# A change to a kernel

A Trainium2 kernel in Tile for eight cores. Each change is traced through the code before it is run; then its result is given, and at the end why.

## The inputs

From the reference program:

~~~python
D_MODEL = 1024
BATCH = 1
SEQ = 1024
DEPTH = 2
HEAD_DIM = 64
GROUP_WIDTH = D_MODEL // 4
MIX_WIDTH = 4 * GROUP_WIDTH
ML_HEADS = GROUP_WIDTH // HEAD_DIM
ML_CHUNK = 64
POOL_WINDOWS = (2, 4, 8, 16)
POOL_GROUPS = len(POOL_WINDOWS)
POOL_CH = GROUP_WIDTH // POOL_GROUPS
DIFF_HEADS = GROUP_WIDTH // HEAD_DIM
DIFF_QK_DIM = HEAD_DIM // 2
GQA_Q_HEADS = GROUP_WIDTH // HEAD_DIM
GQA_KV_HEADS = GQA_Q_HEADS // 2
GQA_GROUP = GQA_Q_HEADS // GQA_KV_HEADS
GRID_W = 64
ROPE_THETA = 10000.0
Q_BLOCK = 128
MEM_LEN = 256
CROSS_HEADS = 4
CROSS_HEAD_DIM = D_MODEL // CROSS_HEADS
D_FF = 256 * math.ceil(8 * D_MODEL / 3 / 256)
CONV_W = 3
EPS = 1e-6
IN_SIZES = (GROUP_WIDTH, GROUP_WIDTH, GROUP_WIDTH, GROUP_WIDTH, 4 * ML_HEADS,
            GROUP_WIDTH,
            DIFF_HEADS * 2 * DIFF_QK_DIM, DIFF_HEADS * 2 * DIFF_QK_DIM, DIFF_HEADS * HEAD_DIM,
            GQA_Q_HEADS * HEAD_DIM, GQA_KV_HEADS * HEAD_DIM, GQA_KV_HEADS * HEAD_DIM)
D_IN = sum(IN_SIZES)
~~~

The reference program's inputs, by name, type and shape, before any split over the cores:

~~~text
x: bfloat16 [1, 1024, 1024]
mem: bfloat16 [1, 256, 1024]
norm_mix: bfloat16 [2, 1024]
w_in: bfloat16 [2, 1024, 2576]
ml_bias_i: bfloat16 [2, 2, 4]
ml_bias_f: bfloat16 [2, 2, 4]
ml_norm: bfloat16 [2, 256]
pool_w: bfloat16 [2, 4, 64, 64]
pool_scale: bfloat16 [2, 256]
diff_qnorm: bfloat16 [2, 32]
diff_knorm: bfloat16 [2, 32]
diff_lambda: bfloat16 [2, 4, 32]
diff_subnorm: bfloat16 [2, 64]
gqa_qnorm: bfloat16 [2, 64]
gqa_knorm: bfloat16 [2, 64]
w_out: bfloat16 [2, 1024, 1024]
norm_cross: bfloat16 [2, 1024]
norm_mem: bfloat16 [2, 1024]
w_cq: bfloat16 [2, 1024, 1024]
w_ckv: bfloat16 [2, 1024, 2048]
cross_qnorm: bfloat16 [2, 256]
cross_knorm: bfloat16 [2, 256]
w_co: bfloat16 [2, 1024, 1024]
norm_ffn: bfloat16 [2, 1024]
w_ffn_in: bfloat16 [2, 1024, 5632]
ffn_conv: bfloat16 [2, 3, 2816]
ffn_conv_b: bfloat16 [2, 2816]
w_ffn_out: bfloat16 [2, 2816, 1024]
~~~

## The kernel

This version passes the check below. Parts that the changes do not touch are left out, as marked.

~~~python
import math
import numpy as np
import ml_dtypes
import concourse.bass as bass
from concourse import mybir
AF = mybir.ActivationFunctionType
OP = mybir.AluOpType
AX = mybir.AxisListType
BF = mybir.dt.bfloat16
F32 = mybir.dt.float32
HF = mybir.dt.float16
GROUPS = [list(range(8))]
ALL = ("core_a", "core_b", "hbm")
D = 1024
# ... lines 15 to 19 left out
NR = 3
# ... lines 21 to 26 left out
def _tables():
# ... lines 28 to 63 left out
    E = np.zeros((128, 4, 16), np.float32)
# ... lines 65 to 86 left out
def kernel(tc, ins, outs):
# ... lines 88 to 92 left out
    with tc.tile_pool(name="cst", bufs=1) as cst, \
            tc.tile_pool(name="wts", bufs=1) as wts, \
            tc.tile_pool(name="act", bufs=1) as act, \
            tc.tile_pool(name="wk", bufs=1) as wk, \
            tc.tile_pool(name="ps", bufs=1, space=bass.MemoryType.PSUM) as psp:
        def P_(tag):
            shp = {"big": [128, 1024], "mid": [128, 512]}[tag]
            return psp.tile(shp, F32, name="p_" + tag, tag=tag, bufs=3 if tag == "big" else 2)
        def PT():
            return psp.tile([128, 1024], HF, name="p_tp", tag="mid", bufs=2)
# ... lines 103 to 108 left out
        idh = cst.tile([128, 128], HF, name="idh")
        dma(out=idh[:], in_=t_ih[:, :])
        gmix = cst.tile([128, D], BF, name="gmix")
# ... lines 112 to 114 left out
        def win_load(l):
# ... lines 116 to 127 left out
            E = tl["e"]
            nc.sync.dma_start(out=E[:, :, 0:256], in_=w[:, :, 0:256])
            nc.sync.dma_start(out=E[:, :, 256:512], in_=w[:, :, 768:1024])
            F = tl["f"]
            nc.sync.dma_start(out=F[:], in_=w[:, :, 1040:1296])
            return A, B, C, Dq, E, F
# ... lines 134 to 156 left out
        mb = [wk.tile([128, D], BF, name="memraw", tag="e", bufs=4) for _ in range(2)]
# ... lines 158 to 160 left out
        for l in range(2):
            wkv.append(wts.tile([128, 8, 256], BF, name="wkv", tag=("r0", "r1")[l]))
            src = ins["w_ckv"][l].rearrange("(a p) n -> p a n", p=128)
            for j in range(2):
                dma(out=wkv[l][:, :, j * 128:(j + 1) * 128], in_=src[:, :, bass.ds(pid * 128 + j * 1024, 128)])
# ... lines 166 to 203 left out
        def late_cols():
            pt = psp.tile([128, 1024], BF, name="p_st", tag="mid", bufs=2)
            nc.tensor.transpose(pt[:, 0:128], stg[:], idb[:])
            nc.vector.tensor_copy(cols[:], pt[:, 0:128])
        def late_ccol():
            for l in range(2):
                pt = psp.tile([128, 1024], BF, name="p_st", tag="mid", bufs=2)
                nc.tensor.transpose(pt[:, 0:88], stc[l][:], idb[0:88, 0:88])
                nc.vector.tensor_copy(ccol[:, l, :], pt[:, 0:88])
        def col(nm, k):
            return cols[:, rows[nm] + k:rows[nm] + k + 1]
        def rsqrt(dst, src, scale):
            n = dst.shape[0]
            nc.scalar.activation(dst, src, AF.Ln, bias=epst[0:n, :], scale=scale)
# ... lines 218 to 227 stand in the diff
            nc.vector.tensor_scalar(h[:], x[:], rs[:], None, OP.mult)
            p = PT()
            for a in range(8):
                nc.tensor.transpose(p[:, a * 128:(a + 1) * 128], h[:, a * 128:(a + 1) * 128], idh[:])
# ... lines 232 to 237 left out
        def rope_gains(l):
            nc.vector.tensor_tensor(out=GC[:, l, :], in0=gb[:, l, :], in1=rope[:, 0:192], op=OP.mult)
            gv = gb[:, l, :].rearrange("p (a b c) -> p a b c", a=6, b=2)
            sv = rope[:, 192:384].rearrange("p (a b c) -> p a b c", a=6, b=2)
            ov = GS[:, l, :].rearrange("p (a b c) -> p a b c", a=6, b=2)
            for b in range(2):
                nc.vector.tensor_tensor(out=ov[:, :, b, :], in0=gv[:, :, 1 - b, :], in1=sv[:, :, b, :], op=OP.mult)
            for t in (GC, GS):
                nc.vector.tensor_scalar(t[:, l, 0:32], t[:, l, 0:32], 32.0 ** -0.5, None, OP.mult)
                nc.vector.tensor_scalar(t[:, l, 64:128], t[:, l, 64:128], 0.125, None, OP.mult)
        rope_gains(0)
        lam = cst.tile([128, 2], F32, name="lam")
        LAM0 = [0.8 - 0.6 * math.exp(-0.3 * l) for l in range(2)]
        def late_lam():
            lt = wk.tile([128, 4, 32], F32, name="lt", tag="xn", bufs=2)
            dv = dlm[:].rearrange("p l (a b d) -> p (l a) b d", a=2, b=2)
            nc.vector.tensor_tensor(out=lt[:], in0=dv[:, :, 0, :], in1=dv[:, :, 1, :], op=OP.mult)
            ls = wk.tile([128, 4], F32, name="ls")
            nc.vector.tensor_reduce(out=ls[:], in_=lt[:], axis=AX.X, op=OP.add)
            nc.scalar.activation(ls[:], ls[:], AF.Exp)
            lsv = ls[:].rearrange("p (l a) -> p l a", a=2)
            nc.vector.tensor_tensor(out=lam[:], in0=lsv[:, :, 0], in1=lsv[:, :, 1], op=OP.subtract)
            for l in range(2):
                nc.vector.tensor_scalar(lam[:, l:l + 1], lam[:, l:l + 1], LAM0[l], None, OP.add)
        biasf = cst.tile([128, 2, 16], F32, name="biasf")
        nc.vector.tensor_copy(biasf[:], smb[:])
        ksl = act.tile([128, 8, 64], HF, name="ksl")
        qsl = act.tile([128, 4, 256], HF, name="qsl")
        gksl = act.tile([128, 2, 128], HF, name="gksl")
        gqsl = act.tile([128, 4, 2, 128], HF, name="gqsl")
# ... lines 268 to 279 stand in the diff
        glF = act.tile([128, 2, 8], F32, name="glF")
        glB = act.tile([128, 2, 8], F32, name="glB")
        nc.gpsimd.memset(glF[:], 0.0)
# ... lines 283 to 285 left out
        def gather(dst, src, pat="R p f -> S p R f"):
            with tc.collective(replica_groups=GROUPS, shared_outs=[dst], sems=1) as cc:
                (recv,) = cc.sems
                inc = cc.remote_dma_broadcast_einops(dst, src, remote_sem=recv, repeat=pat)
                cc.wait_inc(recv, inc, acquire=[dst])
        def gather2(pairs):
            with tc.collective(replica_groups=GROUPS, shared_outs=[d for d, _ in pairs], sems=1) as cc:
                (recv,) = cc.sems
                inc = 0
                for d, sr in pairs:
                    inc += cc.remote_dma_broadcast_einops(d, sr, remote_sem=recv, repeat="R p f -> S p R f")
                cc.wait_inc(recv, inc, acquire=[d for d, _ in pairs])
        def alltoall(dst, src):
            with tc.collective(replica_groups=GROUPS, shared_outs=[dst], sems=1) as cc:
                (recv,) = cc.sems
                inc = cc.remote_dma_broadcast_einops(dst, src, remote_sem=recv, rearrange="R p S f -> S p R f")
                cc.wait_inc(recv, inc, acquire=[dst])
        def mm8(out, lhs, rhs):
            for a in range(8):
                nc.tensor.matmul(out, lhs(a), rhs(a), start=a == 0, stop=a == 7)
        paycs = [act.tile([128, 512], HF, name="payc", tag=f"payc{l}") for l in range(2)]
        def ckv_gather(l):
            t = act.tile([128, 8, 512], HF, name="ckv", tag="ckv")
            gather(t[:], paycs[l][:])
            return t
        def memory_kv():
            memT = wts.tile([128, 8, 256], HF, name="memT", tag="r2")
            for i in range(2):
                junk = wk.tile([128, D], HF, name="junk", tag="yT", bufs=2)
                ss = wk.tile([128, 1], F32, name="ss")
                nc.scalar.activation(junk[:], mb[i][:], AF.Square, accum_out=ss[:])
                rs = wk.tile([128, 1], F32, name="rs")
                rsqrt(rs[:], ss[:], 1.0 / D)
                mn = wk.tile([128, D], HF, name="mn", tag="hrow", bufs=2)
                nc.vector.tensor_scalar(mn[:], mb[i][:], rs[:], None, OP.mult)
                p = PT()
                for a in range(8):
                    nc.tensor.transpose(p[:, a * 128:(a + 1) * 128], mn[:, a * 128:(a + 1) * 128], idh[:])
                nc.vector.tensor_copy(memT[:, :, i * 128:(i + 1) * 128], p[:].rearrange("p (a t) -> p a t", a=8))
            kn = act.tile([128, 4, 256], F32, name="kn", tag="ckv")
            ssk = act.tile([128, 4], F32, name="ssk")
            for l in range(2):
                mt = act.tile([128, 8, 256], HF, name="mt", tag="ff3")
                r = rows["norm_mem"] + 8 * l
                (nc.gpsimd if l else nc.vector).tensor_tensor(out=mt[:], in0=memT[:], in1=cols[:, r:r + 8].unsqueeze(2).to_broadcast([128, 8, 256]), op=OP.mult)
                for i in range(2):
                    p = P_("mid")
                    mm8(p[:, 0:256], lambda a: mt[:, a, i * 128:(i + 1) * 128], lambda a: wkv[l][:, a, :])
                    nc.vector.tensor_copy(kn[:, l * 2 + i, :], p[:, 0:256])
                    jk = wk.tile([128, 256], HF, name="jk", tag="jk", bufs=2)
                    nc.scalar.activation(jk[:, 0:128], kn[:, l * 2 + i, 0:128], AF.Square, accum_out=ssk[:, l * 2 + i:l * 2 + i + 1])
            ssa = act.tile([128, 8, 4], F32, name="ssa")
            gather(ssa[:], ssk[:])
            sst = wk.tile([128, 4, 8], F32, name="sst")
            nc.vector.tensor_tensor(out=sst[:], in0=ssa[:].rearrange("p r j -> p j r"), in1=Pm.unsqueeze(1).to_broadcast([128, 4, 8]), op=OP.mult)
            rk = wk.tile([128, 4], F32, name="rk")
            nc.vector.tensor_reduce(out=rk[:], in_=sst[:], axis=AX.X, op=OP.add)
            rsqrt(rk[:], rk[:], 1.0 / 256)
            for l in range(2):
                payc = paycs[l]
                knb = wk.tile([128, 2, 128], HF, name="knb")
                p = PT()
                for i in range(2):
                    nc.vector.tensor_scalar(knb[:, i, :], kn[:, l * 2 + i, 0:128], rk[:, l * 2 + i:l * 2 + i + 1], None, OP.mult)
                    nc.tensor.transpose(p[:, i * 128:(i + 1) * 128], knb[:, i, :], idh[:])
                    nc.vector.tensor_copy(payc[:, 256 + i * 128:384 + i * 128], kn[:, l * 2 + i, 128:256])
                nc.vector.tensor_scalar(payc[:, 0:256], p[:, 0:256], col("kn", l), None, OP.mult)
        def norm_rope(parts, l):
            for src, n, wdt, off, dsts, lo in parts:
                G = n // wdt
                xn = wk.tile([128, 256], F32, name="xn", tag="xn", bufs=2)
                nc.scalar.activation(xn[:, 0:n], src, AF.Square)
                ss = wk.tile([128, 8], F32, name="qss", bufs=2)
                nc.vector.tensor_reduce(out=ss[:, 0:G], in_=xn[:, 0:n].rearrange("p (g w) -> p g w", g=G), axis=AX.X, op=OP.add)
                rsqrt(ss[:, 0:G], ss[:, 0:G], 1.0 / wdt)
                xv3 = xn[:, 0:n].rearrange("p (g w) -> p g w", g=G)
                nc.vector.tensor_tensor(out=xv3, in0=src.rearrange("p (g w) -> p g w", g=G), in1=ss[:, 0:G].unsqueeze(2).to_broadcast([128, G, wdt]), op=OP.mult)
                t1 = wk.tile([128, 256], F32, name="t1", tag="t1", bufs=2)
                t2 = wk.tile([128, 256], F32, name="t2", tag="t2", bufs=2)
                k = wdt // 32
                for kk in range(k):
                    xv = xn[:, 0:n].rearrange("p (g k b c) -> p g k b c", g=G, k=k, b=2)[:, :, kk]
                    tv = t2[:, 0:n].rearrange("p (g k b c) -> p g k b c", g=G, k=k, b=2)[:, :, kk]
                    for b in range(2):
                        o = off + kk * 32 + b * 16
                        nc.gpsimd.tensor_tensor(out=tv[:, :, b, :], in0=xv[:, :, 1 - b, :], in1=GS[:, l, o:o + 16].unsqueeze(1).to_broadcast([128, G, 16]), op=OP.mult)
                t1v = t1[:, 0:n].rearrange("p (g w) -> p g w", g=G)
                t2v = t2[:, 0:n].rearrange("p (g w) -> p g w", g=G)
                nc.vector.tensor_tensor(out=t1v, in0=xv3, in1=GC[:, l, off:off + wdt].unsqueeze(1).to_broadcast([128, G, wdt]), op=OP.mult)
                if lo is None and len(dsts) == 1:
                    nc.vector.tensor_tensor(out=dsts[0], in0=t1v, in1=t2v, op=OP.add)
                elif lo is None:
                    m = len(dsts)
                    for j in range(m):
                        a1 = t1[:, 0:n].rearrange("p (g m w) -> p g m w", m=m, w=wdt)[:, :, j, :]
                        a2 = t2[:, 0:n].rearrange("p (g m w) -> p g m w", m=m, w=wdt)[:, :, j, :]
                        nc.vector.tensor_tensor(out=dsts[j], in0=a1, in1=a2, op=OP.add)
                else:
                    nc.vector.tensor_tensor(out=t1v, in0=t1v, in1=t2v, op=OP.add)
                    nc.vector.tensor_copy(dsts[0], t1v)
                    nc.vector.tensor_tensor(out=lo, in0=t1v, in1=dsts[0], op=OP.subtract)
        ckv_next = [None]
        def layer(l, W):
            wA, wB, wC, wD, wE, wF = W
# ... lines 390 to 399 left out
            def ring_load(i):
                t = wts.tile([128, 8, 512], BF, name="ring", tag=RING[i])
                ring[i] = t
                if i < 11:
                    nc.sync.dma_start(out=t[:, :, 0:256], in_=wfi[:, :, i * 256:(i + 1) * 256])
                    nc.sync.dma_start(out=t[:, :, 256:512], in_=wfi[:, :, FF + i * 256:FF + (i + 1) * 256])
                else:
                    n, f0 = divmod(i - 11, 3)
# ... lines 408 to 425 stand in the diff
                p = PT()
                for a in range(8):
                    nc.tensor.transpose(p[:, a * 128:(a + 1) * 128], srcr[:, a * 128:(a + 1) * 128], idh[:])
                nc.vector.tensor_copy(dstT[:].rearrange("p a t -> p (a t)"), p[:])
            lhs = lambda a: hT[:, a, :]
            pAB = P_("big")
            pA, pB = pAB[:, 0:512], pAB[:, 512:1024]
            for a in range(8):
# ... lines 434 to 449 stand in the diff
            p = PT()
            kslf = ksl[:].rearrange("p a b -> p (a b)")
            for h in range(4):
                nc.tensor.transpose(p[:, h * 128:(h + 1) * 128], kslf[:, h * 128:(h + 1) * 128], idh[:])
            nc.scalar.copy(pay2[:, 0:512], p[:, 0:512])
# ... lines 455 to 471 stand in the diff
            nc.scalar.activation(ab[:], ab[:], AF.Exp, scale=-1.0)
            nc.scalar.activation(ab[:], ab[:], AF.Ln, bias=1.0)
            lf = wk.tile([128, 8], F32, name="lf")
            nc.vector.scalar_tensor_tensor(lf[:], lfp, 0.0, ab[:], OP.min, OP.subtract)
            nc.gpsimd.tensor_copy(glF[:, 0, 0:4], gl[:, 0, 0, :])
            nc.gpsimd.tensor_copy(glB[:, 0, 4:8], gl[:, 0, 1, :])
            nc.vector.tensor_copy(glF[:, 1, 0:4], lf[:, 0:4])
            nc.vector.tensor_copy(glB[:, 1, 4:8], lf[:, 4:8])
            pR = P_("mid")
# ... lines 481 to 485 left out
            nc.vector.tensor_tensor_scan(br[:], pR[0:8, 128:256], zer8[:], 0.0, OP.add, OP.add)
            ar = wk.tile([8, 2, 128], F32, name="ar", tag="sf")
            nc.vector.tensor_tensor(out=ar[:, 0, :], in0=pR[0:8, 0:128], in1=br[:], op=OP.subtract)
# ... lines 489 to 495 left out
            nc.scalar.activation(ar[:, 1, :], ar[:, 0, :], AF.Exp, bias=nA[:])
            def back(rowsrc, n, name):
                rv = wk.tile([8, n, 128], F32, name="rv", tag="rv")
                nc.vector.tensor_copy(rv[:], rowsrc[:, :, ::-1])
                pb = P_("mid")
# ... lines 501 to 511 left out
            nc.scalar.copy(vml[:, :, 0:64], pC[:, 256:512].rearrange("p (h e) -> p h e", h=4))
            kw = wk.tile([128, 4, 2, 64], HF, name="kw")
            nc.vector.tensor_tensor(out=kw[:], in0=kml[:].unsqueeze(2).to_broadcast([128, 4, 2, 64]), in1=aw[:, 1, :].rearrange("p (d h) -> p h d", d=2).unsqueeze(3).to_broadcast([128, 4, 2, 64]), op=OP.mult)
            pS = P_("mid")
            for h in range(4):
                nc.tensor.matmul(pS[:, h * 65:(h + 1) * 65], kw[:, h].rearrange("p d e -> p (d e)"), vml[:, h, :], start=True, stop=True)
            nc.scalar.copy(pay3[:, 0:260], pS[:, 0:260])
            dg = wk.tile([8, 2, 8], F32, name="dg")
            nc.vector.tensor_tensor(out=dg[:], in0=idf[0:8, 0:8].unsqueeze(1).to_broadcast([8, 2, 8]), in1=gA[:].unsqueeze(2).to_broadcast([8, 2, 8]), op=OP.mult)
            pG = P_("mid")
            nc.tensor.matmul(pG[:, 0:16], one8[:], dg[:].rearrange("p a b -> p (a b)"), start=True, stop=True)
            nc.vector.tensor_copy(pay3f[:, 146:162], pG[:, 0:16])
            pEF = P_("big")
            pEE, pF = pEF[:, 0:512], pEF[:, 512:768]
            mm8(pF, lhs, lambda a: wF[:, a, :])
            u = wk.tile([128, 256], HF, name="u")
            nc.scalar.copy(u[:], pF)
            pE = P_("mid")
            for g in range(4):
                nc.tensor.matmul(pE[(g % 2) * 64:(g % 2) * 64 + 64, (g // 2) * 16:(g // 2) * 16 + 16], u[:, g * 64:(g + 1) * 64], Aedge[:, g, :], start=True, stop=True)
            nc.vector.tensor_copy(pay3[:, 260:292], pE[:, 0:32])
# ... lines 533 to 545 stand in the diff
                nc.scalar.copy(qd[:, :, d, :], pEE[:, 0:256].rearrange("p (h e) -> p h e", h=4))
            og = wk.tile([128, 256], F32, name="og")
            nc.vector.tensor_scalar(og[:], pEE[:, 256:512], -80.0, None, OP.max)
# ... lines 549 to 565 stand in the diff
            kmf = kml[:].rearrange("p h e -> p (h e)")
            for j in range(2):
                nc.tensor.transpose(p[:, j * 128:(j + 1) * 128], kmf[:, j * 128:(j + 1) * 128], idh[:])
            for h in range(4):
                nc.tensor.transpose(p[:, 256 + h * 128:384 + h * 128], qd[:, h].rearrange("p d e -> p (d e)"), idh[:])
            nc.scalar.copy(kT[:].rearrange("p a b -> p (a b)"), p[:, 0:256])
            nc.scalar.copy(mqT[:].rearrange("p a b -> p (a b)"), p[:, 256:768])
            ncm = wk.tile([8, 128], F32, name="ncm")
            nc.vector.tensor_scalar(ncm[:], cml[:], -1.0, None, OP.mult)
            pM = P_("big")
# ... lines 576 to 578 left out
            arg = wk.tile([128, 8, 128], F32, name="arg", tag="a4")
            for hd in range(8):
                nc.vector.scalar_tensor_tensor(arg[:, hd, :], pM[:, hd * 128:(hd + 1) * 128], aw[:, 0, hd:hd + 1], maskneg[:, hd // 4, :], OP.add, OP.min)
            ex = wk.tile([128, 8, 128], HF, name="ex", tag="cv0", bufs=2)
            nc.scalar.activation(ex[:], arg[:], AF.Exp)
            pQ = P_("big")
# ... lines 585 to 589 left out
            wxv = wx[:].rearrange("p (d hh hp) t -> p hp d hh t", d=2, hh=2)
            exv = ex[:].rearrange("p (d hh hp) t -> p hp d hh t", d=2, hh=2)
            for hp_ in range(2):
                nc.vector.tensor_tensor(out=wxv[:, hp_], in0=pQ[:, hp_ * 512:hp_ * 512 + 256].rearrange("p (hh t) -> p hh t", hh=2).unsqueeze(1).to_broadcast([128, 2, 2, 128]), in1=exv[:, hp_], op=OP.mult)
            pI = P_("big")
            for hd in range(8):
                o = (hd // 4) * 512 + (hd % 4) * 65
# ... lines 597 to 672 stand in the diff
            G[3] = g_scores(3)
            g_out(2, *G[2])
            d_max(0)
            d_max(1)
# ... lines 677 to 682 stand in the diff
            nc.gpsimd.tensor_copy(aext[:, 0:8, :], gax[:, :, 8:16])
            gg = wk.tile([128, 8, 8], F32, name="gg")
            nc.gpsimd.tensor_copy(gg[:], gx.rearrange("p r h -> p h r"))
            nc.gpsimd.tensor_tensor(out=tmp[:].rearrange("p i h k -> p i (h k)"), in0=Tt.rearrange("p i h k -> p i (h k)"), in1=gg[:].rearrange("p h r -> p (h r)").unsqueeze(1).to_broadcast([128, 9, 64]), op=OP.mult)
            val = wk.tile([128, 9, 8], F32, name="val")
            nc.vector.tensor_reduce(out=val[:], in_=tmp[:], axis=AX.X, op=OP.add)
            nc.vector.tensor_tensor(out=val[:], in0=val[:], in1=aext[:], op=OP.add)
            nc.vector.tensor_tensor(out=val[:], in0=val[:], in1=Vm, op=OP.add)
            mp = wk.tile([128, 8], F32, name="mp")
            nc.vector.tensor_reduce(out=mp[:], in_=val[:].rearrange("p i h -> p h i"), axis=AX.X, op=OP.max)
            nc.vector.tensor_tensor(out=val[:], in0=val[:], in1=mp[:].unsqueeze(1).to_broadcast([128, 9, 8]), op=OP.subtract)
            nc.scalar.activation(val[:], val[:], AF.Exp)
# ... lines 695 to 704 left out
            nc.vector.tensor_reduce(out=mpr[:], in_=dgm[:], axis=AX.X, op=OP.add)
            nM = wk.tile([8, 128], F32, name="nM")
            nc.vector.tensor_scalar(nM[:], cml[:], mpr[:], -1.0, OP.max, OP.mult)
            sf = wk.tile([8, 3, 128], F32, name="sf", tag="sf")
            nc.scalar.activation(sf[:, 0, :], nM[:], AF.Exp, bias=mpr[:])
            nc.vector.tensor_tensor(out=sf[:, 1, :], in0=nM[:], in1=br[:], op=OP.subtract)
# ... lines 711 to 730 stand in the diff
                nc.tensor.matmul(pP[(g % 2) * 64:(g % 2) * 64 + 64, (g // 2) * 128:(g // 2) * 128 + 128], u[:, g * 64:(g + 1) * 64], Aown[:, g, :], start=True, stop=True)
            hx = wk.tile([128, 2, 16, 8], F32, name="hx", tag="t2", bufs=2)
# ... lines 733 to 735 left out
            nc.vector.tensor_reduce(out=hs[:], in_=hx[:], axis=AX.X, op=OP.add)
            plT = wk.tile([128, 2, 128], HF, name="plT")
            pPv = pP[:, 0:256].rearrange("p (g t) -> p g t", g=2)
            nc.scalar.copy(plT[:, :, 8:120], pPv[:, :, 8:120])
            nc.vector.tensor_tensor(out=plT[:, :, 0:8], in0=pPv[:, :, 0:8], in1=hs[:, :, 0:8], op=OP.add)
            nc.vector.tensor_tensor(out=plT[:, :, 120:128], in0=pPv[:, :, 120:128], in1=hs[:, :, 8:16], op=OP.add)
            for par in range(2):
                pY = P_("mid")
                for gp in range(2):
                    g = gp * 2 + par
                    b = par * 64
                    nc.tensor.matmul(pY[:, gp * 64:(gp + 1) * 64], plT[b:b + 64, gp, :], pw[b:b + 64, l, gp, :], start=True, stop=True)
# ... lines 748 to 753 stand in the diff
                o = d * 512 + h * 65
                for r in range(8):
                    nc.tensor.matmul(pX[:, o:o + 65], mqT[d * 64:d * 64 + 64, h, :], cp[d * 64:d * 64 + 64, r, h, :], start=r == 0, stop=r == 7)
            for hc in range(4, 8):
                E[hc] = d_exp(hc)
                if hc > 4:
                    d_out(hc - 1, E[hc - 1])
            d_out(7, E[7])
            def head_norm(src, mulc):
                sq = wk.tile([128, 4, 64], F32, name="hsq", tag="t1", bufs=2)
                nc.vector.tensor_tensor(out=sq[:], in0=src[:], in1=src[:], op=OP.mult)
                s4 = wk.tile([128, 4], F32, name="s4", bufs=2)
                nc.vector.tensor_reduce(out=s4[:], in_=sq[:], axis=AX.X, op=OP.add)
# ... lines 767 to 769 left out
                nc.vector.tensor_tensor(out=src[:], in0=src[:], in1=s4[:].unsqueeze(2).to_broadcast([128, 4, 64]), op=OP.mult)
            nd = wk.tile([128, 2, 4, 65], F32, name="nd", tag="a4")
# ... lines 772 to 774 left out
            nc.vector.tensor_tensor(out=nd[:], in0=nd[:], in1=nI[:], op=OP.add)
# ... lines 776 to 778 left out
            nc.vector.reciprocal(dn[:], dn[:])
            hm = wk.tile([128, 2, 4, 64], F32, name="hm", tag="yT", bufs=2)
# ... lines 781 to 783 left out
            nc.vector.tensor_tensor(out=ha[:], in0=hm[:, 0], in1=hm[:, 1], op=OP.add)
# ... lines 785 to 788 left out
            head_norm(od, 1.0 - lam0)
            nc.vector.tensor_tensor(out=y[:, 512:768].rearrange("p (h e) -> p h e", h=4), in0=od[:], in1=dsn[:, l, :].unsqueeze(1).to_broadcast([128, 4, 64]), op=OP.mult)
            def proj_residual(rows_bf, w):
                yT = wk.tile([128, 8, 128], HF, name="yT", tag="yT", bufs=2)
                p = PT()
                for a in range(8):
                    nc.tensor.transpose(p[:, a * 128:(a + 1) * 128], rows_bf[:, a * 128:(a + 1) * 128], idh[:])
                nc.vector.tensor_copy(yT[:].rearrange("p a t -> p (a t)"), p[:])
                add_proj(yT, w)
            def add_proj(yT, w):
                for n in range(2):
                    po = P_("mid")
                    mm8(po[:], lambda a: yT[:, a, :], lambda a: w[n][:, a, :])
                    nc.vector.tensor_tensor(out=x[:, n * 512:(n + 1) * 512], in0=x[:, n * 512:(n + 1) * 512], in1=po[:], op=OP.add)
            proj_residual(y, wo)
            ring_load(3)
            ring_load(4)
            hT2 = wk.tile([128, 8, 128], HF, name="hT")
            layer_norm_T(rows["norm_cross"] + 8 * l, hT2[:])
            q4 = wk.tile([128, D], HF, name="q4", tag="hrow", bufs=2)
            sc4 = wk.tile([128, 4], F32, name="sc4")
            q4T = wk.tile([128, 4, 2, 128], HF, name="q4T", tag="yT", bufs=2)
            for n in range(2):
                pq = P_("mid")
                mm8(pq[:], lambda a: hT2[:, a, :], lambda a: wq[n][:, a, :])
                nc.vector.tensor_copy(q4[:, n * 512:(n + 1) * 512], pq[:])
                for j in range(2):
                    jk = wk.tile([128, 256], HF, name="jk2", tag="jk", bufs=2)
                    nc.scalar.activation(jk[:], pq[:, j * 256:(j + 1) * 256], AF.Square, accum_out=sc4[:, n * 2 + j:n * 2 + j + 1])
                p = PT()
                for a in range(4):
                    nc.tensor.transpose(p[:, a * 128:(a + 1) * 128], q4[:, n * 512 + a * 128:n * 512 + (a + 1) * 128], idh[:])
# ... lines 821 to 824 left out
            ring_load(5)
            ring_load(6)
            pc = P_("big")
# ... lines 828 to 830 left out
            for h in range(4):
                for j in range(2):
                    nc.tensor.matmul(pc[:, h * 256:(h + 1) * 256], q4T[:, h, j, :], ckv[:, 2 * h + j, 0:256], start=j == 0, stop=j == 1)
            for h in range(4):
                pch = pc[:, h * 256:(h + 1) * 256]
                s1 = slice(h, h + 1)
                nc.vector.tensor_reduce(out=nm[:, s1], in_=pch, axis=AX.X, op=OP.max, negate=True)
                nc.vector.tensor_tensor(out=nm[:, s1], in0=nm[:, s1], in1=sc4[:, s1], op=OP.mult)
                nc.scalar.activation(pr[:, h, :], pch, AF.Exp, bias=nm[:, s1], scale=sc4[:, s1], accum_out=sm[:, s1])
            for h in range(4):
                s1 = slice(h, h + 1)
                nc.vector.reciprocal(sm[:, s1], sm[:, s1])
                nc.vector.tensor_scalar(pr[:, h, :], pr[:, h, :], sm[:, s1], None, OP.mult)
            prT = wk.tile([128, 8, 128], HF, name="prT", tag="yT", bufs=2)
            p = PT()
            prf = pr[:].rearrange("p h m -> p (h m)")
            for a in range(8):
                nc.tensor.transpose(p[:, a * 128:(a + 1) * 128], prf[:, a * 128:(a + 1) * 128], idh[:])
# ... lines 849 to 858 left out
            hTu = wk.tile([128, 8, 128], HF, name="hT")
# ... lines 860 to 921 left out
~~~

## The check

Each version is built for the chip and then run in the instruction-level simulator with its race detector on. The run must end, and the outputs must be finite and agree with the reference within bounds. A version can fail by a data race, a semaphore race, a deadlock, NaN or inf, wrong values, a read of memory that it has not written, or a refusal by the build. The simulator fills memory that was never written with NaN and refuses most reads of bytes that still belong to an earlier tile. Tile gives a tile its slot at its first write; tiles of one tag take their slots in the order in which the code first writes them, while other ready work may be reordered; a deadlock over slots is found when the kernel is built.

## Change 1, to the kernel above

~~~diff
--- before.py
+++ after.py
@@ -218,10 +218,16 @@
             nc.scalar.activation(dst, dst, AF.Exp, scale=-0.5)
         def bcl(ap, shape):
             return ap.to_broadcast(shape)
+        def sumsq():
+            junk = wk.tile([128, D], HF, name="junk", tag="yT", bufs=2)
+            s2 = wk.tile([128, 2], F32, name="s2")
+            for n in range(2):
+                nc.scalar.activation(junk[:, n * 512:(n + 1) * 512], x[:, n * 512:(n + 1) * 512], AF.Square, accum_out=s2[:, n:n + 1])
+            ss = wk.tile([128, 1], F32, name="ss")
+            nc.vector.tensor_tensor(out=ss[:], in0=s2[:, 0:1], in1=s2[:, 1:2], op=OP.add)
+            return ss
         def layer_norm_T(gain_row, dst):
-            junk = wk.tile([128, D], HF, name="junk", tag="yT", bufs=2)
-            ss = wk.tile([128, 1], F32, name="ss")
-            nc.scalar.activation(junk[:], x[:], AF.Square, accum_out=ss[:])
+            ss = sumsq()
             rs = wk.tile([128, 1], F32, name="rs")
             rsqrt(rs[:], ss[:], 1.0 / D)
             h = wk.tile([128, D], HF, name="h", tag="hrow", bufs=2)
@@ -268,12 +274,13 @@
         for t in (ksl, qsl, gksl, gqsl):
             nc.gpsimd.memset(t[:], 0.0)
         nc.gpsimd.memset(ksl[:, :, 32:33], 1.0)
-        pay1 = act.tile([128, 386], HF, name="pay1")
+        pay1 = act.tile([128, 256], HF, name="pay1")
+        pay1v = act.tile([128, 130], HF, name="pay1v")
         pay2 = act.tile([128, 512], HF, name="pay2")
         pay2v = act.tile([128, 260], HF, name="pay2v")
         pay3f = act.tile([128, 162], F32, name="pay3")
         pay3 = pay3f[:].bitcast(HF)
-        nc.gpsimd.memset(pay1[:, 256:386].rearrange("p (h e) -> p h e", h=2)[:, :, 64:65], 1.0)
+        nc.gpsimd.memset(pay1v[:].rearrange("p (h e) -> p h e", h=2)[:, :, 64:65], 1.0)
         nc.gpsimd.memset(pay2v[:].rearrange("p (h e) -> p h e", h=4)[:, :, 64:65], 1.0)
         vml = act.tile([128, 4, 65], HF, name="vml")
         nc.gpsimd.memset(vml[:, :, 64:65], 1.0)
@@ -408,18 +415,17 @@
                     nf = min(8, NF - f0 * 8)
                     nc.sync.dma_start(out=t[:, 0:nf, :], in_=wfo[:, f0 * 8:f0 * 8 + nf, n * 512:(n + 1) * 512])
             hT = wk.tile([128, 8, 128], HF, name="hT")
-            junk = wk.tile([128, D], HF, name="junk", tag="yT", bufs=2)
-            ss = wk.tile([128, 1], F32, name="ss")
-            nc.scalar.activation(junk[:], x[:], AF.Square, accum_out=ss[:])
+            xg = wk.tile([128, D], F32, name="xg", tag="a4")
+            for n in range(2):
+                nc.vector.tensor_tensor(out=xg[:, n * 512:(n + 1) * 512], in0=x[:, n * 512:(n + 1) * 512], in1=gmix[:, n * 512:(n + 1) * 512], op=OP.mult)
+            ss = sumsq()
+            hTl = wk.tile([128, 8, 128], HF, name="hTl", tag="yT", bufs=2)
             rs = wk.tile([128, 1], F32, name="rs")
             rsqrt(rs[:], ss[:], 1.0 / D)
-            h32 = wk.tile([128, D], F32, name="h32", tag="a4")
-            nc.vector.scalar_tensor_tensor(h32[:], x[:], rs[:], gmix[:], OP.mult, OP.mult)
-            hTl = wk.tile([128, 8, 128], HF, name="hTl", tag="yT", bufs=2)
             hh = wk.tile([128, D], HF, name="hh", tag="hrow", bufs=2)
-            nc.vector.tensor_copy(hh[:], h32[:])
+            nc.vector.tensor_scalar(hh[:], xg[:], rs[:], None, OP.mult)
             hl = wk.tile([128, D], HF, name="hl", tag="hrow", bufs=2)
-            nc.vector.tensor_tensor(out=hl[:], in0=h32[:], in1=hh[:], op=OP.subtract)
+            nc.vector.scalar_tensor_tensor(hl[:], xg[:], rs[:], hh[:], OP.mult, OP.subtract)
             if l == 0:
                 nc.sync.dma_start(out=gmix[:], in_=ins["norm_mix"][1:2, :].to_broadcast([128, D]))
             for srcr, dstT in ((hh, hT), (hl, hTl)):
@@ -434,16 +440,20 @@
                 nc.tensor.matmul(pA[:, 0:272], hT[:, a, :], wA[:, a, :], start=a == 0, stop=False)
             for a in range(8):
                 nc.tensor.matmul(pA[:, 0:128], hTl[:, a, :], wA[:, a, 0:128], start=False, stop=a == 7)
-            mm8(pB, lhs, lambda a: wB[:, a, :])
+            for a in range(8):
+                mm_ = nc.tensor.matmul(pB, hT[:, a, :], wB[:, a, :], start=a == 0, stop=a == 7)
+                if a == 0:
+                    tc.keep_in_program_order(mm_)
             norm_rope([(pA[:, 0:128], 128, 64, 128, [gksl[:, :, 0:64]], gksl[:, :, 64:128])], l)
-            v1 = pay1[:, 256:386].rearrange("p (h e) -> p h e", h=2)
+            v1 = pay1v[:].rearrange("p (h e) -> p h e", h=2)
             nc.scalar.copy(v1[:, :, 0:64], pA[:, 128:256].rearrange("p (h e) -> p h e", h=2))
             p = PT()
             for h in range(2):
                 nc.tensor.transpose(p[:, h * 128:(h + 1) * 128], gksl[:, h, :], idh[:])
             nc.scalar.copy(pay1[:, 0:256], p[:, 0:256])
-            kv1 = act.tile([128, 8, 386], HF, name="kv1", tag="ff1")
-            gather(kv1[:], pay1[:])
+            kv1 = act.tile([128, 8, 256], HF, name="kv1", tag="ff1")
+            kv1v = act.tile([128, 8, 130], HF, name="kv1v")
+            gather2([(kv1[:], pay1[:]), (kv1v[:], pay1v[:])])
             norm_rope([(pB[:, 0:256], 256, 32, 32, [ksl[:, :, 0:32]], None)], l)
             v2 = pay2v[:].rearrange("p (h e) -> p h e", h=4)
             nc.scalar.copy(v2[:, :, 0:64], pB[:, 256:512].rearrange("p (h e) -> p h e", h=4))
@@ -455,17 +465,35 @@
             kv2 = act.tile([128, 8, 512], HF, name="kv2")
             kv2v = act.tile([128, 8, 260], HF, name="kv2v")
             gather2([(kv2[:], pay2[:]), (kv2v[:], pay2v[:])])
-            gv = pA[:, 256:272].rearrange("p (d t h) -> p t d h", d=2, t=2)
-            bv = biasf[:, l, :].rearrange("p (t d h) -> p t d h", t=2, d=2)
-            gl = wk.tile([128, 2, 2, 4], F32, name="gl")
-            nc.vector.tensor_tensor(out=gl[:], in0=gv, in1=bv, op=OP.add)
             pDC = P_("big")
             pD, pC = pDC[:, 0:512], pDC[:, 512:1024]
             for a in range(8):
                 nc.tensor.matmul(pD, hT[:, a, :], wD[:, a, :], start=a == 0, stop=False)
             for a in range(8):
                 nc.tensor.matmul(pD[:, 256:512], hTl[:, a, :], wD[:, a, 256:512], start=False, stop=a == 7)
+            qsv = qsl[:].rearrange("p s c -> p (s c)")
+            if l:
+                for j in range(2):
+                    nc.gpsimd.memset(qsl[:, :, j * 192 + 32:j * 192 + 33], 0.0)
+            norm_rope([(pD[:, 256:512], 256, 64, 64, [gqsl[:, :, 0, 0:64]], gqsl[:, :, 1, 0:64]),
+                       (pD[:, 0:256], 256, 32, 0, [qsl[:, :, j * 192:j * 192 + 32] for j in range(2)], None)], l)
+            nc.gpsimd.tensor_copy(gqsl[:, :, 0, 64:128], gqsl[:, :, 0, 0:64])
+            qTg = wk.tile([128, 8, 128], HF, name="qTg")
+            qTd = wk.tile([128, 8, 128], HF, name="qTd")
+            qTm = wk.tile([128, 8, 128], HF, name="qTm", tag="hT")
+            def transposed(dstT, src, s0, ns):
+                p = PT()
+                for s_ in range(ns):
+                    nc.tensor.transpose(p[:, s_ * 128:(s_ + 1) * 128], src[:, (s0 + s_) * 128:(s0 + s_ + 1) * 128], idh[:])
+                nc.scalar.copy(dstT[:, s0:s0 + ns, :].rearrange("p a b -> p (a b)"), p[:, 0:ns * 128])
+            transposed(qTg, gqsl[:].rearrange("p a b c -> p (a b c)"), 0, 8)
+            transposed(qTd, qsv, 0, 8)
+            y = act.tile([128, D], HF, name="y")
             mm8(pC, lhs, lambda a: wC[:, a, :])
+            gv = pA[:, 256:272].rearrange("p (d t h) -> p t d h", d=2, t=2)
+            bv = biasf[:, l, :].rearrange("p (t d h) -> p t d h", t=2, d=2)
+            gl = wk.tile([128, 2, 2, 4], F32, name="gl")
+            nc.vector.tensor_tensor(out=gl[:], in0=gv, in1=bv, op=OP.add)
             lfp = gl[:, 1].rearrange("p d h -> p (d h)")
             ab = wk.tile([128, 8], F32, name="ab")
             nc.vector.scalar_tensor_tensor(ab[:], lfp, -1.0, lfp, OP.mult, OP.max)
@@ -533,13 +561,6 @@
             mlxf = act.tile([128, 8, 162], F32, name="mlx", tag="ff2")
             gather(mlxf[:], pay3f[:])
             mlx = mlxf[:].bitcast(HF)
-            qsv = qsl[:].rearrange("p s c -> p (s c)")
-            if l:
-                for j in range(2):
-                    nc.gpsimd.memset(qsl[:, :, j * 192 + 32:j * 192 + 33], 0.0)
-            norm_rope([(pD[:, 256:512], 256, 64, 64, [gqsl[:, :, 0, 0:64]], gqsl[:, :, 1, 0:64]),
-                       (pD[:, 0:256], 256, 32, 0, [qsl[:, :, j * 192:j * 192 + 32] for j in range(2)], None)], l)
-            nc.gpsimd.tensor_copy(gqsl[:, :, 0, 64:128], gqsl[:, :, 0, 0:64])
             mm8(pEE, lhs, lambda a: wE[:, a, :])
             qd = wk.tile([128, 4, 2, 64], HF, name="qd")
             for d in range(2):
@@ -549,17 +570,66 @@
             nc.scalar.activation(og[:], og[:], AF.Exp, scale=-1.0)
             nc.scalar.activation(og[:], og[:], AF.Ln, bias=1.0)
             nc.scalar.activation(og[:], og[:], AF.Exp, scale=-1.0)
-            y = act.tile([128, D], HF, name="y")
-            qTg = wk.tile([128, 8, 128], HF, name="qTg")
-            qTd = wk.tile([128, 8, 128], HF, name="qTd")
-            qTm = wk.tile([128, 8, 128], HF, name="qTm", tag="hT")
-            def transposed(dstT, src, s0, ns):
+            def g_scores(hc):
+                kvh = hc // 2
+                pm = P_("big")
+                for half in range(2):
+                    kk = kv1[:, half * 4:half * 4 + 4, kvh * 128:(kvh + 1) * 128]
+                    o = pm[:, half * 512:(half + 1) * 512]
+                    nc.tensor.matmul(o, qTg[:, 2 * hc, :], kk, start=True, stop=False)
+                    nc.tensor.matmul(o, qTg[0:64, 2 * hc + 1, :], kk[0:64], start=False, stop=True)
+                ng = wk.tile([128, 2], F32, name="ng", bufs=3)
+                nc.vector.tensor_reduce(out=ng[:, 0:1], in_=pm[:], axis=AX.X, op=OP.max, negate=True)
+                ep = wk.tile([128, 1024], HF, name="ep", tag="e", bufs=4)
+                nc.scalar.activation(ep[:], pm[:], AF.Exp, bias=ng[:, 0:1], accum_out=ng[:, 1:2])
+                return ep, ng
+            def g_out(hc, ep, ng):
                 p = PT()
-                for s_ in range(ns):
-                    nc.tensor.transpose(p[:, s_ * 128:(s_ + 1) * 128], src[:, (s0 + s_) * 128:(s0 + s_ + 1) * 128], idh[:])
-                nc.scalar.copy(dstT[:, s0:s0 + ns, :].rearrange("p a b -> p (a b)"), p[:, 0:ns * 128])
-            transposed(qTg, gqsl[:].rearrange("p a b c -> p (a b c)"), 0, 8)
-            transposed(qTd, qsv, 0, 8)
+                for kb in range(8):
+                    nc.tensor.transpose(p[:, kb * 128:(kb + 1) * 128], ep[:, kb * 128:(kb + 1) * 128], idh[:])
+                eT = wk.tile([128, 1024], HF, name="eT", tag="e", bufs=4)
+                if hc % 2:
+                    nc.scalar.copy(eT[:], p[:])
+                else:
+                    nc.vector.tensor_copy(eT[:], p[:])
+                pa = P_("mid")
+                for kb in range(8):
+                    nc.tensor.matmul(pa[:, 0:64], eT[:, kb * 128:(kb + 1) * 128], kv1v[:, kb, (hc // 2) * 65:(hc // 2) * 65 + 64], start=kb == 0, stop=kb == 7)
+                nc.vector.reciprocal(ng[:, 1:2], ng[:, 1:2])
+                nc.vector.tensor_scalar(y[:, 768 + hc * 64:832 + hc * 64], pa[:, 0:64], ng[:, 1:2], None, OP.mult)
+            negm = wk.tile([128, 8], F32, name="negm")
+            def d_max(hc):
+                pm = P_("big")
+                for half in range(2):
+                    nc.tensor.matmul(pm[:, half * 512:(half + 1) * 512], qTd[:, hc, :], kv2[:, half * 4:half * 4 + 4, (hc // 2) * 128:(hc // 2) * 128 + 128], start=True, stop=True)
+                nc.vector.tensor_reduce(out=negm[:, hc:hc + 1], in_=pm[:], axis=AX.X, op=OP.max, negate=True)
+            def d_shift(g):
+                for j in range(2):
+                    nc.vector.tensor_copy(qsl[:, 2 * g:2 * g + 2, j * 192 + 32:j * 192 + 33], negm[:, 4 * g:4 * g + 4].rearrange("p (s j) -> p s j", j=2)[:, :, j:j + 1])
+                transposed(qTm, qsv, 4 * g, 4)
+            od = wk.tile([128, 4, 64], F32, name="od")
+            def d_exp(hc):
+                pe = P_("big")
+                for kb in range(8):
+                    nc.tensor.matmul(pe[:, kb * 128:(kb + 1) * 128], kv2[:, kb, (hc // 2) * 128:(hc // 2) * 128 + 128], qTm[:, hc, :], start=True, stop=True)
+                e = wk.tile([128, 1024], HF, name="e", tag="e", bufs=4)
+                nc.scalar.activation(e[:], pe[:], AF.Exp)
+                return e
+            def d_out(hc, e):
+                h, c = hc // 2, hc % 2
+                pa = P_("mid")
+                for kb in range(8):
+                    nc.tensor.matmul(pa[:, 0:65], e[:, kb * 128:(kb + 1) * 128], kv2v[:, kb, h * 65:h * 65 + 65], start=kb == 0, stop=kb == 7)
+                rc = wk.tile([128, 1], F32, name="rc", bufs=2)
+                nc.vector.reciprocal(rc[:], pa[:, 64:65])
+                if c == 0:
+                    nc.vector.tensor_scalar(od[:, h, :], pa[:, 0:64], rc[:], None, OP.mult)
+                else:
+                    nc.vector.tensor_scalar(rc[:], rc[:], lam[:, l:l + 1], -1.0, OP.mult, OP.mult)
+                    nc.vector.scalar_tensor_tensor(od[:, h, :], pa[:, 0:64], rc[:], od[:, h, :], OP.mult, OP.add)
+            G = {}
+            G[0] = g_scores(0)
+            G[1] = g_scores(1)
             kT = wk.tile([128, 2, 128], HF, name="kT")
             mqT = wk.tile([128, 4, 128], HF, name="mqT")
             p = PT()
@@ -597,76 +667,6 @@
                 nc.tensor.matmul(pI[:, o:o + 65], wx[:, hd, :], vml[:, hd % 4, :], start=True, stop=True)
             nI = wk.tile([128, 2, 4, 65], F32, name="nI", tag="cv0", bufs=2)
             nc.scalar.copy(nI[:].rearrange("p d h e -> p d (h e)"), pI[:].rearrange("p (d c) -> p d c", d=2)[:, :, 0:260])
-            if l == 0:
-                late_cols()
-                memory_kv()
-                ckv_next[0] = ckv_gather(0)
-                late_lam()
-                rope_gains(1)
-                late_ccol()
-            ckv = ckv_next[0]
-            for i in range(NR):
-                ring_load(i)
-            def g_scores(hc):
-                kvh = hc // 2
-                pm = P_("big")
-                for half in range(2):
-                    kk = kv1[:, half * 4:half * 4 + 4, kvh * 128:(kvh + 1) * 128]
-                    o = pm[:, half * 512:(half + 1) * 512]
-                    nc.tensor.matmul(o, qTg[:, 2 * hc, :], kk, start=True, stop=False)
-                    nc.tensor.matmul(o, qTg[0:64, 2 * hc + 1, :], kk[0:64], start=False, stop=True)
-                ng = wk.tile([128, 2], F32, name="ng", bufs=3)
-                nc.vector.tensor_reduce(out=ng[:, 0:1], in_=pm[:], axis=AX.X, op=OP.max, negate=True)
-                ep = wk.tile([128, 1024], HF, name="ep", tag="e", bufs=4)
-                nc.scalar.activation(ep[:], pm[:], AF.Exp, bias=ng[:, 0:1], accum_out=ng[:, 1:2])
-                return ep, ng
-            def g_out(hc, ep, ng):
-                p = PT()
-                for kb in range(8):
-                    nc.tensor.transpose(p[:, kb * 128:(kb + 1) * 128], ep[:, kb * 128:(kb + 1) * 128], idh[:])
-                eT = wk.tile([128, 1024], HF, name="eT", tag="e", bufs=4)
-                if hc % 2:
-                    nc.scalar.copy(eT[:], p[:])
-                else:
-                    nc.vector.tensor_copy(eT[:], p[:])
-                pa = P_("mid")
-                for kb in range(8):
-                    nc.tensor.matmul(pa[:, 0:64], eT[:, kb * 128:(kb + 1) * 128], kv1[:, kb, 256 + (hc // 2) * 65:320 + (hc // 2) * 65], start=kb == 0, stop=kb == 7)
-                nc.vector.reciprocal(ng[:, 1:2], ng[:, 1:2])
-                nc.vector.tensor_scalar(y[:, 768 + hc * 64:832 + hc * 64], pa[:, 0:64], ng[:, 1:2], None, OP.mult)
-            negm = wk.tile([128, 8], F32, name="negm")
-            def d_max(hc):
-                pm = P_("big")
-                for half in range(2):
-                    nc.tensor.matmul(pm[:, half * 512:(half + 1) * 512], qTd[:, hc, :], kv2[:, half * 4:half * 4 + 4, (hc // 2) * 128:(hc // 2) * 128 + 128], start=True, stop=True)
-                nc.vector.tensor_reduce(out=negm[:, hc:hc + 1], in_=pm[:], axis=AX.X, op=OP.max, negate=True)
-            def d_shift(g):
-                for j in range(2):
-                    nc.vector.tensor_copy(qsl[:, 2 * g:2 * g + 2, j * 192 + 32:j * 192 + 33], negm[:, 4 * g:4 * g + 4].rearrange("p (s j) -> p s j", j=2)[:, :, j:j + 1])
-                transposed(qTm, qsv, 4 * g, 4)
-            od = wk.tile([128, 4, 64], F32, name="od")
-            def d_exp(hc):
-                pe = P_("big")
-                for kb in range(8):
-                    nc.tensor.matmul(pe[:, kb * 128:(kb + 1) * 128], kv2[:, kb, (hc // 2) * 128:(hc // 2) * 128 + 128], qTm[:, hc, :], start=True, stop=True)
-                e = wk.tile([128, 1024], HF, name="e", tag="e", bufs=4)
-                nc.scalar.activation(e[:], pe[:], AF.Exp)
-                return e
-            def d_out(hc, e):
-                h, c = hc // 2, hc % 2
-                pa = P_("mid")
-                for kb in range(8):
-                    nc.tensor.matmul(pa[:, 0:65], e[:, kb * 128:(kb + 1) * 128], kv2v[:, kb, h * 65:h * 65 + 65], start=kb == 0, stop=kb == 7)
-                rc = wk.tile([128, 1], F32, name="rc", bufs=2)
-                nc.vector.reciprocal(rc[:], pa[:, 64:65])
-                if c == 0:
-                    nc.vector.tensor_scalar(od[:, h, :], pa[:, 0:64], rc[:], None, OP.mult)
-                else:
-                    nc.vector.tensor_scalar(rc[:], rc[:], lam[:, l:l + 1], -1.0, OP.mult, OP.mult)
-                    nc.vector.scalar_tensor_tensor(od[:, h, :], pa[:, 0:64], rc[:], od[:, h, :], OP.mult, OP.add)
-            G = {}
-            G[0] = g_scores(0)
-            G[1] = g_scores(1)
             g_out(0, *G[0])
             G[2] = g_scores(2)
             g_out(1, *G[1])
@@ -677,6 +677,20 @@
             g_out(3, *G[3])
             d_max(2)
             d_max(3)
+            d_shift(0)
+            E = {}
+            d_max(4)
+            E[0] = d_exp(0)
+            d_max(5)
+            E[1] = d_exp(1)
+            d_out(0, E[0])
+            d_max(6)
+            E[2] = d_exp(2)
+            d_out(1, E[1])
+            d_max(7)
+            E[3] = d_exp(3)
+            d_out(2, E[2])
+            d_shift(1)
             gax = mlxf[:, :, 146:162]
             gx = gax[:, :, 0:8]
             tmp = wk.tile([128, 9, 8, 8], F32, name="Tg", tag="cv0", bufs=2)
@@ -711,20 +725,6 @@
             nc.vector.tensor_tensor(out=sf[:, 2, :], in0=nM[:], in1=cml[:], op=OP.add)
             nc.scalar.activation(sf[:, 1:3, :], sf[:, 1:3, :], AF.Exp)
             sfn = back(sf[:], 3, "sfn")
-            d_shift(0)
-            E = {}
-            d_max(4)
-            E[0] = d_exp(0)
-            d_max(5)
-            E[1] = d_exp(1)
-            d_out(0, E[0])
-            d_max(6)
-            E[2] = d_exp(2)
-            d_out(1, E[1])
-            d_max(7)
-            E[3] = d_exp(3)
-            d_out(2, E[2])
-            d_shift(1)
             d_out(3, E[3])
             pP = P_("mid")
             for g in range(4):
@@ -748,6 +748,16 @@
                 yv = y[:, 256:512].rearrange("p (gp gi e) -> p gp gi e", gp=2, gi=2)[:, :, par, :]
                 sv = psc[:, l, :].rearrange("p (gp gi e) -> p gp gi e", gp=2, gi=2)[:, :, par, :]
                 nc.vector.tensor_tensor(out=yv, in0=pY[:, 0:128].rearrange("p (a b) -> p a b", a=2), in1=sv, op=OP.mult)
+            if l == 0:
+                late_cols()
+                memory_kv()
+                ckv_next[0] = ckv_gather(0)
+                late_lam()
+                rope_gains(1)
+                late_ccol()
+            ckv = ckv_next[0]
+            for i in range(NR):
+                ring_load(i)
             pX = P_("big")
             for hd in range(8):
                 d, h = hd // 4, hd % 4
~~~

### Trace

1. The hunks, in order.
 - 218: `sumsq()` splits the Square into two halves (`junk` tag yT, `s2`, `ss`).
 - 268: `pay1` is split into `pay1` (256 columns) and `pay1v` (130), and the memset of ones moves to `pay1v`.
 - 408: `xg` (tag a4) replaces `h32`, and the gain is applied before the row scale.
 - 434: the pB matmuls are written out with `keep_in_program_order`, and the gather becomes `gather2` into `kv1` (ff1) and `kv1v`.
 - 455: Q's norm_rope, `qTg`, `qTd` and `y` move before the pC matmuls, and the gate add moves after them.
 - 533 and 549: the old places are emptied, and the attention helpers with G[0] and G[1] move before `kT`.
 - 597: the layer-0 block (`late_cols`, `memory_kv`, `ckv_gather`, `late_lam`, `rope_gains(1)`, `late_ccol`) and the ring loads leave this place.
 - 677 and 711: `d_shift(0)` through `d_shift(1)`, with d_out(0) to d_out(2), move before the mLSTM combine.
 - 748: the layer-0 block and the ring loads reappear after the pY loop.

2. `sumsq`. Trip n=0 writes junk columns 0:512 and `s2[:, 0:1]`; trip n=1 writes columns 512:1024 and `s2[:, 1:2]`. The add reads both columns after both writes. The accumulator outputs are separate columns, and the Trainium skill states that an ACTIVATE can give an accumulator output along the free dim. The sum is the same up to rounding. Closed.

3. `xg`. It is x times gmix in F32, and `hh` = fp16(xg·rs). `hl` is `scalar_tensor_tensor(hl, xg, rs, hh, OP.mult, OP.subtract)` = xg·rs − hh, the low part as before. Is gmix overwritten too early? The layer-0 DMA into gmix follows both xg multiplies in the code, so it is a write after a tracked read. `arg` and `nd` take tag a4 later, after the last xg read by `hl`. Closed.

4. `pay1v` and `kv1v`. The memset sets column 64 of both 65-wide heads. `nc.scalar.copy(v1[:, :, 0:64], ...)` sets the rest, so all 130 columns are written. `gather2` sums both increments and waits with `acquire` on both destinations. Readers: `kv1[..., kvh*128:(kvh+1)*128]` with kvh 0 or 1 ends at 256, and `kv1v[:, kb, (hc//2)*65 : +64]` ends at 129. Both are in bounds. `keep_in_program_order` is a builder call whose body is not printed; it only constrains order.

5. PSUM slots "big" (3). pAB takes one, and pDC the second. pAB stays until the gate add reads pA[:, 256:272], which now follows the pC matmuls. pEF takes the third. g_scores(0) needs a slot: pAB was last read at the gate add, earlier in the code. g_scores(1) can follow pDC, whose last printed read is the `vml` copy from pC. pM follows when a score tile or pEF is freed, since `og` has read pEE by then. Every wait points backwards in the code. Closed.

6. Slots "mid" (2). The PT tiles of `transposed` are consumed at once by `nc.scalar.copy`. In the moved D block, each `pa` is consumed inside its own d_out. At the new place of the layer-0 block, the last mid tile is pY, already read into y. Closed.

7. Tag "e" (4 slots). `mb` holds two slots as `memraw` until `memory_kv`, which now comes after `g_out(3)` and `d_out(3)`. Can two slots carry G and D? G[0] and G[1] take both. In g_out(0) the transposes read ep0 before the eT write, and eT reads only `p`, so ep0's slot is free for eT. ep2 then takes eT's slot after the `pa` matmuls. d_exp(0) and d_exp(1) take two, d_out(0) frees one before d_exp(2), and d_out(1) one before d_exp(3). With slots taken from a free pool there is no cycle.

8. `qTm` shares tag hT with `hT`. Its first write is in `d_shift(0)`. hT's last reads are the pF and pEE matmuls, both earlier. `transposed(qTd, qsv, 0, 8)` now runs early, and d_shift's write of columns 32 and 224 of qsl comes after. For l=1 the memset to 0.0 precedes `transposed(qTd, ...)`. Closed.

9. The gate add and the Q rope. pD is complete after its eight low-part matmuls, and norm_rope reads pD after that. pC is in the other 512-column half, which is another bank. `gqsl[:, :, 0, 64:128]` is copied before `transposed(qTg)`. Closed.

10. The layer-0 block moves over other code. Which values that it produces are read between the old place and the new one?
 - `cols`: in the printed lines crossed, no `col(` or `cols[` occurs; the readers include `memory_kv` and the later layer norms.
 - `ckv`: read first at the cross-attention matmuls, after the new place.
 - GC and GS for l=1: read in layer 1.
 - `ccol`: no printed reader in the crossed lines.
 - `lam`: d_out, in the c == 1 branch, has `nc.vector.tensor_scalar(rc[:], rc[:], lam[:, l:l + 1], -1.0, OP.mult, OP.mult)`.

11. Follow `lam` at l = 0. `lam = cst.tile([128, 2], F32, name="lam")` writes nothing. The printed writers are inside `late_lam`: the subtract into `lam[:]`, then the add of LAM0. The printed call is in the `if l == 0` block, now after the pY loop. The reads in code order:
 - `d_out(0, E[0])`: hc=0, c=0, no read.
 - `d_out(1, E[1])`: hc=1, c=1, reads lam[:, 0:1].
 - `d_out(2, E[2])`: c=0, no read.
 - `d_out(3, E[3])`: c=1, reads it again, still before pP.
 - The layer-0 block then runs `late_lam()`.
 - d_out(5) and d_out(7) would read a written value.

 In the version before, `late_lam()` stood before `G[0]`, so all four odd calls came after the write.

12. Could reordering repair this? Tile derives dependencies from the traced order, so the later write is a write after a read of `lam` and cannot supply the earlier read. Could an omitted line write it? Another call of `late_lam` would have to stand in an omitted line; none is printed, and the diff moves the visible call. On the printed lines, d_out(1) reads a tile that has no first write, hence no slot or data at that point.

13. Remaining places. `memory_kv` now uses yT, hrow, jk, ckv, ff3 and r2 after the layer's earlier users of yT and hrow are finished. `kn` is read into `payc` before `ckv` takes its tag. The ring loads still follow `memory_kv`, so wkv in r0 and r1 and memT in r2 are read first. SBUF growth is a few small tiles; the total cannot be formed.

14. Weighing. The slot pressure on "e" is tight but closes. The certain fault, on every schedule, is the layer-0 read of `lam` by d_out(1) and d_out(3) ahead of `late_lam()`. It should be met as a read of memory never written. If the read were let through, the NaN fill would spread via `rc` into `od` and the output, which makes E the second possibility; a refusal by the builder is the third.

Verdict before the run: it reads memory that it has not written, or goes out of bounds (chance of passing: 4 in 100).

### Result

The version read memory that it had not written, or went out of bounds.

~~~text
concourse.bass_interp.WorkerFailure: Worker process crashed during simulation: 1 (exit code 1), 2 (exit code 1), 3 (exit code 1), 4 (exit code 1), 5 (exit code 1), 6 (exit code 1), 7 (exit code 1), 8 (exit code 1)
Worker 1 raised RuntimeError: Attempt to read data for sbuf tensor lam_211 (id: 43) accessed memory that's uninitialized
(The other workers' errors are in this exception's `raised`, and on stderr.)
~~~

## Trying a fix

Step 11 found this fault: `lam_211` in the message is the tile `lam`, read at layer 0 by `d_out(1, E[1])` before `late_lam()`. Only that call must move back; placed before `G = {}`, it precedes every odd `d_out`.

~~~diff
--- before.py
+++ after.py
@@ -628,4 +628,6 @@
                     nc.vector.tensor_scalar(rc[:], rc[:], lam[:, l:l + 1], -1.0, OP.mult, OP.mult)
                     nc.vector.scalar_tensor_tensor(od[:, h, :], pa[:, 0:64], rc[:], od[:, h, :], OP.mult, OP.add)
+            if l == 0:
+                late_lam()
             G = {}
             G[0] = g_scores(0)
@@ -753,5 +755,4 @@
                 memory_kv()
                 ckv_next[0] = ckv_gather(0)
-                late_lam()
                 rope_gains(1)
                 late_ccol()
~~~

Both columns of `lam` are now written before `d_out(1)`, `d_out(3)` and all later readers. `late_lam` needs no PSUM and adds no tile; its `lt` takes an "xn" slot after the Q `norm_rope` calls. Its input `dlm` is likely loaded before the layers. The failing version already passed the build, so slots and space should hold. The remaining risk is a second early read, of `cols` or `ccol` in left-out lines, or a race that the crash hid. Chance of passing: 83 in 100.

The patched version passed the check.

The run confirms that the early read of `lam` is gone and that no second fault met the check; the patched version was not run on a chip. The patch cures the fault: `late_lam()` again stands before `G[0]`, and the rest of the moved block stays behind the pY loop. It gives up only the deferral of that one call. That `dlm` is loaded before the layers was a guess at left-out lines. No run tested the other hunks alone.

## Why change 1 failed

The rule is that a tile must be written before it is read; it comes from the check's text. Tile takes dependencies from traced order, so a write traced later cannot feed an earlier read. Before the change, `late_lam()` stood ahead of `G[0]` in the code, and that order alone protected the reads in `d_out`.

The result on a chip would be harmed too: by the code, layer 0 would multiply `rc` by whatever those bytes held and add `pa` times that into `od`. Not run on a chip.

The trace in hindsight. The forecast was right. Step 11 decided it. Step 12's phrase "hence no slot or data at that point" is right of the build, where a tile gets its slot at its first write. The message shows the simulator reading `sbuf tensor lam_211 (id: 43)`, so in the run the tile had a place in memory; data alone was missing. Step 14's alternatives, the NaN spread and a builder refusal, are settled: the build went through and the read itself was refused. Step 4 on `keep_in_program_order` and step 13 on the ring tags rested on unprinted lines. Steps 5 to 7, on slots, are supported by the patched version, which keeps that layout and passed.

To carry over. When a call that writes tiles is moved later in the code, or its readers are moved ahead of it, list each tile that the call writes and check that the first read of the values it writes there still comes after the write. Include readers inside helper functions, in branches taken for certain arguments only.
